# A change to a kernel

A Trainium2 kernel in raw Bass. Each change is traced through the code before it is run; then its result is given, and at the end why.

## The inputs

From the reference program:

~~~python
D_MODEL = 1024
BATCH = 1
SEQ = 512
DEPTH = 2
GRID_W = 64
CTX_LEN = 256
N_MIXERS = 2
CHUNK_A = 128
D_A = 2 * D_MODEL
GROUPS_A = 8
RET_HEADS = 4
RET_DK = D_MODEL // RET_HEADS
RET_DV = 2 * RET_DK
RET_CHUNK = 128
QK_W = RET_HEADS * RET_DK
V_W = RET_HEADS * RET_DV
B_IN_W = 2 * QK_W + 3 * V_W
ROPE_BASE = 10000.0
D_FF = 4 * D_MODEL
LN_EPS = 1e-5
DN_ALPHA = (2 * DEPTH) ** 0.25
DN_BETA = (8 * DEPTH) ** -0.25
N_A_LAYERS = (DEPTH + 1) // 2
N_B_LAYERS = DEPTH // 2
kernel_name = 'hybrid_gmlp_retention_deepnorm_dit'
_drawn_inputs = setup_inputs
def setup_inputs(seed: int = 0) -> dict:
    key = jax.random.key(seed)
    ks = jax.random.split(key, 26)
    f32 = jnp.float32
    def nrm(k, shape, scale=1.0):
        return jax.random.normal(k, shape, f32) * scale
    h_idx = jnp.arange(RET_HEADS, dtype=f32)
    decay_base = -(5.0 + h_idx) * jnp.log(2.0)
    return {
        'x': nrm(ks[0], (BATCH, SEQ, D_MODEL)),
        'c': nrm(ks[1], (BATCH, D_MODEL)),
        'ctx': nrm(ks[2], (BATCH, CTX_LEN, D_MODEL)),
        'c_ctx': nrm(ks[3], (D_MODEL,)),
        'ada_w': nrm(ks[4], (DEPTH, D_MODEL, 6 * D_MODEL), D_MODEL ** -0.5),
        'ada_b': nrm(ks[5], (DEPTH, 6 * D_MODEL), 0.02),
        'ln1_g': 1.0 + nrm(ks[6], (DEPTH, D_MODEL), 0.02),
        'ln1_b': nrm(ks[7], (DEPTH, D_MODEL), 0.02),
        'ln2_g': 1.0 + nrm(ks[8], (DEPTH, D_MODEL), 0.02),
        'ln2_b': nrm(ks[9], (DEPTH, D_MODEL), 0.02),
        'ffn_w1': nrm(ks[10], (DEPTH, D_MODEL, D_FF), D_MODEL ** -0.5),
        'ffn_w2': nrm(ks[11], (DEPTH, D_FF, D_MODEL), D_FF ** -0.5 * DN_BETA),
        'a_w_in': nrm(ks[12], (N_A_LAYERS, D_MODEL, 2 * D_A), D_MODEL ** -0.5),
        'a_b_in': nrm(ks[13], (N_A_LAYERS, 2 * D_A), 0.02),
        'a_ln_g': 1.0 + nrm(ks[14], (N_A_LAYERS, D_A), 0.02),
        'a_ln_b': nrm(ks[15], (N_A_LAYERS, D_A), 0.02),
        'a_w_s': nrm(ks[16], (N_A_LAYERS, GROUPS_A, CHUNK_A, CHUNK_A), CHUNK_A ** -0.5),
        'a_b_s': 1.0 + nrm(ks[17], (N_A_LAYERS, GROUPS_A, CHUNK_A), 0.02),
        'a_w_out': nrm(ks[18], (N_A_LAYERS, D_A, D_MODEL), D_A ** -0.5 * DN_BETA),
        'b_w_in': nrm(ks[19], (N_B_LAYERS, D_MODEL, B_IN_W), D_MODEL ** -0.5),
        'b_decay': jnp.broadcast_to(decay_base, (N_B_LAYERS, 2, RET_HEADS)) + nrm(ks[20], (N_B_LAYERS, 2, RET_HEADS), 0.05),
        'b_w_out': nrm(ks[21], (N_B_LAYERS, V_W, D_MODEL), V_W ** -0.5 * DN_BETA),
    }
def setup_inputs(seed=0):
    import zlib
    import numpy as np
    out = dict(_drawn_inputs(seed))
    spreads = {}
    factors = {'a_b_in': 8.0, 'a_ln_g': 8.0, 'a_ln_b': 8.0, 'a_b_s': 8.0}
    for name, (base, spread) in spreads.items():
        noise = np.random.default_rng([zlib.crc32(name.encode()), seed]).standard_normal(out[name].shape)
        drawn = base * np.exp(spread * noise) if base else spread * noise
        out[name] = jnp.asarray(drawn.astype(out[name].dtype))
    for name, factor in factors.items():
        out[name] = (out[name] * factor).astype(out[name].dtype)
    return out
~~~

## The kernel

This version passes the check below. Parts that the changes do not touch are left out, as marked.

~~~python
import math
from contextlib import ExitStack
import concourse.bass as bass
from concourse import mybir
F32 = mybir.dt.float32
F32R = mybir.dt.float32r
ACT = mybir.ActivationFunctionType
ALU = mybir.AluOpType
P = 128
D = 1024
KC = D // P
LAT, CTX = 4, 2
TILES0 = LAT + CTX
# ... lines 14 to 19 left out
HEADS, DK, DV = 4, 256, 512
CH = 4
PIECES_A = 2048 // 512
PIECES_F = 4096 // 512
UNIT = 1024
RAW, SPL = 4, 2
# ... lines 26 to 41 left out
def _blocks(order, unit, half1, swept, phase=None):
    out = []
    early = [(f"ln0.{kc}", ln_at(phase, 0, kc)[0], "AD"[kc % 2]) for kc in range(LN_EARLY[phase])] if phase else []
    if phase in ("ln0a", "ln0b"):
# ... lines 46 to 59 left out
def _mod(group, units, rows=None):
# ... lines 61 to 111 left out
GATES = [(1, 0, True), (6, 2, True), (5, 4, True), (3, 6, True), (7, 6, True), (2, 0, False), (4, 6, False)]
# ... lines 113 to 115 left out
    for q, b, _ in products:
# ... lines 117 to 128 left out
     dict(units=8, stage=2 * CH, full=2 * CH, add=2 * TILES0)),
    ("gmlpz", 1, _GMLP + _blocks(LN_ORDER["ln0a"], 4, HALF1["gmlpz"], TILES0 - 1, "ln0a"),
     dict(units=8, stage=2 * CH, full=2 * CH, add=2 * TILES0)),
# ... lines 132 to 135 left out
     dict(units=8, splits=CH + len(PRODUCTS0), stage=2 * CH, full=6, add=2 * TILES0)),
# ... lines 137 to 139 left out
     dict(units=20, splits=12 + 2 * len(GATES), stage=18, full=16, add=2 * LAT)),
# ... lines 141 to 145 left out
     dict(units=8, stage=CH, full=CH)),
# ... lines 147 to 159 left out
BASE = {}
_sum = dict.fromkeys(PER["v"], 0)
for _n in ORDER:
    BASE[_n] = dict(_sum)
# ... lines 164 to 166 left out
def count(kind, phase, i, j):
    return i * PER[phase][kind] + (BASE[phase][kind] + j + 1)
def before(kind, phase, i=0):
    return i * PER[phase][kind] + BASE[phase][kind]
def step_of(phase, i, label):
    return count("step", phase, i, [s[0] for s in STEPS[phase]].index(label))
# ... lines 173 to 175 left out
def drained(phase, i, label):
    steps = STEPS[phase]
    at = [s[0] for s in steps].index(label)
    who = steps[at][2]
    mine = [s[0] for s in steps if s[2] == who]
    for order in OTHER_ORDER.get(phase, ()):
        if label in order:
            first = min(mine.index(x) for x in order)
# ... lines 184 to 189 left out
def occupants(phase, i, label):
    steps = STEPS[phase]
    at = [s[0] for s in steps].index(label)
# ... lines 193 to 197 left out
    if not (isinstance(i, int) and i == 0) and not implied(phase, label):
        same = [s for s in steps if s[1] == bank][-1]
        who, value = drained(phase, i, same[0])
# ... lines 201 to 209 left out
def build(nc, w_units, mod0_units, mod1_units, xT_d, x_d, ctx_d, cols_d, cvec_d, wsT_d, bs_d, bv_d, ln_d, decay_d, dist_d, rope_d,
          small_d, out_d):
    keep = ExitStack()
    with keep:
        def sem(name):
            return keep.enter_context(nc.semaphore(name))
        def sb(name, shape, dt=F32, scope=keep):
            return scope.enter_context(nc.sbuf_tensor(name, shape, dt))
        hT_hi = sb("hT_hi", [P, KC, TOK0], F32R)
        hT_lo = sb("hT_lo", [P, KC, TOK0], F32R)
        raw = sb("raw", [P, RAW, UNIT])
# ... lines 221 to 224 left out
        stage = sb("stage", [P, 2, 512])
# ... lines 226 to 286 left out
        lnbc0 = sb("lnbc0", [P, 2, D], scope=at_norm)
# ... lines 288 to 315 left out
        gx21, gx22, gx11 = (sb(f"gx{x}", [P, UNIT], scope=at_gates) for x in ("21", "22", "11"))
# ... lines 317 to 336 left out
        w_in = [sem(f"w_in{s}") for s in range(RAW)]
# ... lines 338 to 347 left out
        t_base0 = [sem(f"t_base0_{x}") for x in range(4)]
        t_sum0 = [sem(f"t_sum0_{x}") for x in range(4)]
# ... lines 350 to 357 left out
        shifted0 = sem("shifted0")
# ... lines 359 to 369 left out
        mode_in = [[sem(f"mode_in{x}_{g}") for g in range(len(MOD_LOADS[x]))] for x in range(EIGHTHS)]
# ... lines 371 to 378 left out
        lo_done = sem("lo_done")
# ... lines 380 to 384 left out
        stage_lo = sem("stage_lo")
# ... lines 386 to 400 left out
        res_mul = sem("res_mul")
        res_base = sem("res_base")
        res_added = sem("res_added")
        lnbc_scaled = sem("lnbc_scaled")
# ... lines 405 to 419 left out
        mod_used = sem("mod_used")
        mod0_used = sem("mod0_used")
# ... lines 422 to 427 stand in the diff
        def res(t):
            return res_lat[:, t, :] if t < LAT else res_ctx[:, t - LAT, :]
        def gate_of(t):
            return gate_lat if t < LAT else gate_ctx
        def unit_in(phase, i, k):
            if phase in ("heads", "headz"):
                return head_unit_in(i + (HEADS - 1 if phase == "headz" else 0), k)
# ... lines 435 to 466 stand in the diff
              "headz": {OUT + 1 + n: xw1[n] for n in range(3)},
              "ffn1z": {0: [x[:, :] for x in in_scr], 1: (w_hi[:, 0, :], w_lo[:, 0, :]), 2: (w_hi[:, 1, :], w_lo[:, 1, :]),
                        3: [x[:, :] for x in in_v1], 4: [x[:, :] for x in in_scr], 5: xw1[0], 6: xw1[1], 7: xw1[2]},
              "ffn0a": {1: [x[:, :] for x in in_mod1], 2: [x[:, :] for x in in_s4]},
              "heads": {1: [x[:, :] for x in in_s4], 2: [x[:, :] for x in in_mod1]},
# ... lines 472 to 475 left out
        def halves_of(phase, k, i=0):
# ... lines 477 to 489 left out
        B11, B12, B22, B21 = range(4)
        T3, T1, T2, T4 = range(4)
        S3, S1, S2, S4 = range(4)
        BLOCK_RAW = {CH: B11, CH + 2: B21, CH + 6: B22}
        BLOCK_SUM = {CH + 1: T3, CH + 3: T4, CH + 4: T1, CH + 5: T2}
        UNIT_OF = (0, 2, 3, 1)
# ... lines 496 to 501 left out
        first, second = slice(0, KC // 2), slice(KC // 2, KC)
        t_first, t_second = slice(0, HALF0), slice(HALF0, TOK0)
        OPERANDS0 = {1: (hT_hi[:, first, t_first], hT_lo[:, first, t_first]), 6: (s2_hi, s2_lo), 5: (s1_hi, s1_lo), 3: (s4_hi, s4_lo),
                     7: (hT_hi[:, first, t_second], hT_lo[:, first, t_second]), 2: (hT_hi[:, second, t_first], hT_lo[:, second, t_first]),
                     4: (hT_hi[:, second, t_second], hT_lo[:, second, t_second])}
# ... lines 507 to 513 stand in the diff
        GATE_OPERANDS = {1: (hT_hi[:, first, g_first], hT_lo[:, first, g_first]),
                         6: (kcs(s_y[:, 0, :]), kcs(s_y[:, 1, :])), 5: (kcs(s_gs[:, 0, :]), kcs(s_gs[:, 1, :])),
                         3: (kcs(s_q[:, 0, :]), kcs(s_q[:, 1, :])), 7: (kcs(s_q[:, 0, :]), kcs(s_q[:, 1, :])),
# ... lines 517 to 562 left out
        def ln_stage(phase, m, w):
            if m < 2:
                return stage[:, m, 0:w]
            if phase == "ln1a":
                return ln_st1[:, m - 2, 0:w]
            return ln_st0[:, m - 2, 0:w]
# ... lines 569 to 575 stand in the diff
        BWD_AT = [1536, 2048, 1664, 1024]
        XN_V = PIECES_A * TILES0
        XN_BASE = {"ln0a": XN_V, "ln0b": XN_V + 5, "ln1a": XN_V + 10}
        NB_BASE = {"ln0a": 0, "ln0b": 5, "ln1a": 10}
        XL_BASE = {"ln0a": 0, "ln0b": 1, "ln1a": 2}
# ... lines 581 to 612 left out
        block = keep.enter_context(nc.Block())
        @block.sync
        def _(sp):
            def weights(u, i=0, per=0):
                if u >= RAW:
                    more = BASE["ffn1a"]["splits"] - BASE["ffn1a"]["units"] if u >= BASE["ffn1a"]["units"] else 0
                    sp.wait_ge(lo_done, i * per + (u - RAW + 1 + more))
                sp.dma_start(raw[:, u % RAW, :], w_units[i * per + u]).then_inc(w_in[u % RAW], 16)
            def mods_q(q, n):
                sp.wait_ge(pe_step, mod_done("v0", 0, 2 * (q - 2) + 1, n))
                s = KC * (q % 2) + n
                unit = mod0_units[KC * (q // 2) + n].rearrange("p (b h c) -> p b h c", b=2, h=2)[:, :, q % 2, :]
                sp.dma_start(mod_q[s].rearrange("p (b c) -> p b c", b=2), unit).then_inc(modq_in[s], 16)
# ... lines 626 to 745 left out
            def piece_loads(p):
                at, split = BASE["ffn0"]["units"] + 8 * p, before("splits", *piece0(p))
# ... lines 748 to 768 left out
                sp.wait_ge(t_sum0[T4], 16 * (p + 1))
# ... lines 770 to 806 left out
            def head_loads(h):
                phase, i = head_at(h)
                at, split = BASE["heads"]["units"] + 20 * h, before("splits", phase, i)
# ... lines 810 to 858 stand in the diff
            sp.wait_ge(pe_step, step_of("headz", 0, "ob0"))
            load_lnbc(lnbc1, 4)
            sp.wait_ge(dve_drain, drained("headz", 0, "down1.0")[1])
            load_gate(3, 1)
            def load_base(p, x):
                if p:
                    sp.wait_ge(lo_done, before("splits", "ffn1", p - 1) + T_SPLIT[x] + 1)
                sp.dma_start(wsum[:, x, :], w_units[BASE["ffn1"]["units"] + 8 * p + CH + UNIT_OF[T_BASE[x]]]).then_inc(t_base[x], 16)
            for u in range(at + 2, at + 6):
                weights(u)
            sp.wait_ge(pe_step, step_of("ffn1a", 0, "up3.0"))
# ... lines 870 to 873 left out
            for p in range(PIECES_F - 2):
                at, split = BASE["ffn1"]["units"] + 8 * p, before("splits", "ffn1", p)
# ... lines 876 to 878 left out
                for x in range(4):
                    sp.wait_ge(lo_done, split + x + 1)
                    load(at + 9 if x == B12 else at + CH + UNIT_OF[x], x)
                sp.wait_ge(lo_done, split + CH + 1)
# ... lines 883 to 885 left out
                sp.wait_ge(lo_done, split + CH + 3)
# ... lines 887 to 890 left out
                sp.wait_ge(lo_done, split + CH + NPROD)
                load(at + 10, B22)
            for k in range(CH):
                sp.wait_ge(lo_done, before("splits", "ffn1z") + k + 1)
# ... lines 895 to 908 left out
        def _(pe):
            def free(phase, i, label):
                for who, value in occupants(phase, i, label):
                    pe.wait_ge(DRAIN[who], value)
# ... lines 913 to 950 left out
            def down(phase, i, k0, tiles, a_hi, a_lo, ready, late=None, rows=None, columns=None, rows1=None, columns1=None):
                for half in range(2):
                    for q in range(2):
# ... lines 954 to 968 left out
                        if late and half == 0:
                            first, last_t = late[:-1], late[-1]
# ... lines 971 to 1091 left out
            def ln(phase, g, kcs):
                t0, t1 = LN_GROUPS[phase][g]
                if g == 0:
                    pe.wait_ge(xn_ready, XN_BASE[phase] + (t1 - t0))
                else:
                    pe.wait_ge(xn_ready, XN_BASE[phase] + LN_ACT[phase])
                    pe.wait_ge(xn_last, XL_BASE[phase] + len(LN_ORDER[phase]) - LN_ACT[phase])
                for kc in kcs:
                    free(ln_in(phase, g, kc), 0, f"ln{g}.{kc}")
                    b, at = ln_at(phase, g, kc)
                    for t in range(t0, t1):
                        last = nc.tensor.transpose(bank[b][:, at + (t - t0) * P:at + (t - t0 + 1) * P],
                                                   res(t)[:, kc * P:(kc + 1) * P], ident[:, :])
                    last.then_inc(pe_step, 1)
# ... lines 1106 to 1441 left out
            def ffn1(phase, p, first=False):
# ... lines 1443 to 1446 left out
                def ready(c, t):
                    if t == 0:
                        pe.wait_ge(stage_lo, count("stage", phase, p, c))
# ... lines 1450 to 1453 left out
            def strassen(p):
                for c in range(CH):
                    feature_unit("ffn1", p, c, [(f"up{c}.0", 0, TOKL)])
                for n, (q, b, opens) in enumerate(PRODUCTS):
                    pe.wait_ge(lo_done, before("splits", "ffn1", p) + CH + n + 1)
                    pe.wait_ge(stage_lo, count("stage", "ffn1", p, n))
# ... lines 1460 to 1477 left out
        @block.scalar
        def _(act):
            def split_hi(phase, i, k, used):
                if isinstance(i, int) and count("units", phase, i, k) > TOTAL["units"]:
                    return
# ... lines 1483 to 1490 stand in the diff
                    act.wait_ge(pe_step, used)
                nc.scalar.activation(halves_of(phase, k, i)[0], raw[:, s, :], ACT.Copy).then_inc(hi_done, 1)
            def stage_split(phase, i, j, out, width):
                q = BASE[phase]["stage"] + j
# ... lines 1495 to 1498 left out
            def used_unit(phase, i, k):
                return step_of(phase, i, UNIT_END[phase][k])
            def block_hi(p, n):
# ... lines 1502 to 1507 left out
                else:
                    s, value = unit_in("ffn1", p, CH + BLOCK_RAW[n] if n >= CH else n)
                    act.wait_ge(w_in[s], value)
# ... lines 1511 to 1513 left out
            def block0_hi(p, n):
                phase, i = piece0(p)
                if n in SUM0_OF:
                    act.wait_ge(t_sum0[SUM0_OF[n]], 16 * (p + 1))
                    src = wsum0[:, SLOT0[SUM0_OF[n]], :]
                else:
                    s, value = unit_in(phase, i, UNIT0_OF[n])
                    act.wait_ge(w_in[s], value)
# ... lines 1522 to 1527 left out
            def ffn0(p):
# ... lines 1529 to 1534 left out
                def relu(j):
                    act.wait_ge(pe_step, step_of(phase, i, f"q2.{j}"))
                    act.wait_ge(stage_lo, count("stage", phase, i, 4 + j) - 2)
# ... lines 1538 to 1622 left out
            def ln(phase):
                def normalise(n):
                    t = LN_ORDER[phase][n]
                    act.wait_ge(nbias_ready, NB_BASE[phase] + n + 1)
                    nc.scalar.activation(res(t), res(t), ACT.Identity, bias=nbias[:, n:n + 1], scale=rstd[:, t:t + 1])\
                        .then_inc(xn_ready, 1)
                for n in range(min(LN_ACT[phase], LAT)):
                    normalise(n)
                act.wait_ge(col_ready, COL_READY[phase])
                scale, shift = COLS[phase]
                for g, (t0, t1) in enumerate(LN_GROUPS[phase]):
                    v, w = (0 if t0 < LAT else 1), (t1 - t0) * P
                    for kc in range(0, KC, 2):
                        m = (KC * g + kc) // 2
                        odd = kc + 1
                        if m == 2 and LN_ACT[phase] > LAT:
                            normalise(LAT)
                        act.wait_ge(pe_step, step_of(ln_in(phase, g, odd), 0, f"ln{g}.{odd}"))
                        act.wait_ge(stage_lo, BASE[phase]["stage"])
                        b, at = ln_at(phase, g, kc)
                        nc.scalar.activation(ln_stage(phase, m, w), bank[b][:, at:at + w], ACT.Identity,
                                             bias=shift[:, kc, v:v + 1], scale=scale[:, kc, v:v + 1])\
                            .then_inc(act_drain, 1)
                        b, at = ln_at(phase, g, odd)
                        nc.scalar.activation(hT_hi[:, odd, t0 * P:t1 * P], bank[b][:, at:at + w], ACT.Identity,
                                             bias=shift[:, odd, v:v + 1], scale=scale[:, odd, v:v + 1])\
                            .then_inc(stage_hi, 1)
                        act.wait_ge(act_drain, drained(ln_in(phase, g, kc), 0, f"ln{g}.{kc}")[1])
                        nc.scalar.activation(hT_hi[:, kc, t0 * P:t1 * P], ln_stage(phase, m, w), ACT.Copy)\
                            .then_inc(stage_hi, 1)
                act.wait_ge(stage_lo, BASE[phase]["stage"] + 2 * KC)
# ... lines 1654 to 1790 left out
            def operand1_hi(n):
                _, src, out = SUMS1[n]
                act.wait_ge(s_sum0, 4 + n + 1)
                nc.scalar.activation(out[:, 0, :], src[:, :], ACT.Copy).then_inc(s_hi0, 1)
            def head(phase, i, h, first=False):
# ... lines 1796 to 1820 left out
                        .then_inc(exp_done, 1)
                for t in range(TILES0):
# ... lines 1823 to 1829 stand in the diff
                        .then_inc(act_drain, 1)
                def gate_split(n):
                    split_hi(phase, i, GATE + n, step_of(phase, i, f"s{TILES0 - 1}") if n < 4 else used_unit(phase, i, GATE + n - 4))
# ... lines 1833 to 1883 left out
                split_hi(phase, i, OUT, used_unit(phase, i, OUT - 2))
                gate(2, "g4.0")
                gate(3, "g4.1")
                if phase == "heads":
                    split_hi(phase, i, OUT + 1, used_unit(phase, i, OUT - 1))
# ... lines 1889 to 1903 stand in the diff
                        split_hi(phase, i, k, used_unit(phase, i, k - 2))
            head("heads", 0, 0, True)
            with nc.scalar.Fori(1, HEADS - 1) as h:
                head("heads", h, h)
            head("headz", 0, HEADS - 1)
# ... lines 1909 to 1917 left out
            def scale_part(t, c, step):
                act.wait_ge(end_step, step)
                act.wait_ge(rstd_ready, BASE_STAT["ln1b"] + t + 1)
                nc.scalar.activation(res(t)[:, c], res(t)[:, c], ACT.Copy, scale=rstd[:, t:t + 1]).then_inc(scaled, 1)
# ... lines 1922 to 1934 left out
        def _(dve):
# ... lines 1936 to 1940 left out
            def split_lo(phase, i, k):
                if isinstance(i, int) and count("units", phase, i, k) > TOTAL["units"]:
                    return
                dve.wait_ge(hi_done, count("splits", phase, i, k))
                s, _ = unit_in(phase, i, k)
                hi, lo = halves_of(phase, k, i)
                tt(lo, raw[:, s, :], f32(hi), ALU.subtract).then_inc(lo_done, 1)
            def stage_lo_part(phase, i, j, out, hi, width):
# ... lines 1949 to 1953 left out
                tt(out, src, f32(hi), ALU.subtract).then_inc(stage_lo, 1)
            def stage_slot(phase, i, j, width):
# ... lines 1956 to 1958 left out
                dve.wait_ge(stage_lo, count("stage", phase, i, j) - 2)
# ... lines 1960 to 2028 left out
                e = BASE[phase]["add"] + half * tiles + t
                dve.wait_ge(pe_step, step_of(phase, i, f"down{half}.{t}"))
                if not (isinstance(i, int) and e + i * PER[phase]["add"] < 2):
                    dve.wait_ge(res_added, count("add", phase, i, half * tiles + t) - 2)
# ... lines 2033 to 2242 left out
            def gate_sum(a, half, done):
                dve.wait_ge(dve_drain, drained("ffn1", PIECES_F - 3, "q3.1")[1])
                if done:
                    dve.wait_ge(combined[a - 1], 16)
                g = gate_lat[:, half * 512:(half + 1) * 512].unsqueeze(1).to_broadcast([P, 2, 512])
                if a == NEG21:
                    stt(whole(a), whole(a), -1.0, g, ALU.mult, ALU.mult).then_inc(fold_mul, 1)
                else:
                    tt(whole(a), whole(a), g, ALU.mult).then_inc(fold_mul, 1)
# ... lines 2252 to 2508 left out
            def mod_product(n):
# ... lines 2510 to 2515 left out
                unit = mod1[:, n % SLOTS_M1, :]
# ... lines 2517 to 2534 left out
            def gate_unit(k):
                slot, value = unit_in("ffn1z", 0, k)
                dve.wait_ge(w_in[slot], value)
                half = (k - CH) // 2
                w = raw[:, slot, :].rearrange("p (a b) -> p a b", a=2)
                tt(w, w, gate_lat[:, half * 512:(half + 1) * 512].unsqueeze(1).to_broadcast([P, 2, 512]), ALU.mult)\
                    .then_inc(gated, 1)
# ... lines 2542 to 2548 left out
            def ffn(phase, i, groups, width, a_hi, a_lo, tiles):
                for c in range(CH):
# ... lines 2551 to 2570 left out
                    if phase == "ffn0a":
                        if c == 0:
                            dve.wait_ge(stage_lo, before("stage", "ffn0a"))
                            dve.wait_ge(lnbc_scaled, 1)
# ... lines 2575 to 2580 left out
                        for t in ((0,), (1, 2), (3, 4), (5,))[c]:
                            tt(res(t), res(t), lnbc0[:, 0, :], ALU.mult).then_inc(res_mul, 1)
# ... lines 2583 to 2587 left out
                if phase == "ffn0a":
# ... lines 2589 to 2604 left out
                    dve.wait_ge(shifted0, 16 * TILES0)
# ... lines 2606 to 2622 left out
            down_blocks("ffn0z", "ln0b", lambda: mod1_columns("ffn0z", 0))
            ln_split("ln0b", {1: lambda: second_half("ffn0z", 5, "ln0b")}, {2: lambda: normalise("ln0b", 5)})
            dve.wait_ge(act_drain, before("A", "heads"))
            dve.wait_ge(gate_in, 80)
            dve.wait_ge(rope_in, 16)
# ... lines 2628 to 2633 stand in the diff
                _, src, out = SUMS1[n]
                dve.wait_ge(s_hi0, 4 + n + 1)
                tt(out[:, 1, :], src[:, :], f32(out[:, 0, :]), ALU.subtract).then_inc(s_lo0, 1)
            def head(phase, i, h, first=False):
# ... lines 2638 to 2654 left out
                if not first:
                    split_lo(phase, i, 2)
                split_lo(phase, i, 3)
# ... lines 2658 to 2684 stand in the diff
                    dve.wait_ge(s_sum0, 4 + 3)
                    tt(kcs(gx22[:, :]), kcs(gx11[:, :]), f32(hT_hi[:, second, g_first]), ALU.add).then_inc(x_whole, 1)
# ... lines 2687 to 2778 left out
                def y_low(t):
                    dve.wait_ge(psum_hi, h * 10 + (TILES0 + LAT - t))
                    tt(act_lo1[:, :, t * P:(t + 1) * P], bank[4 + t][:, :].rearrange("p (a b) -> p a b", a=CH),
                       f32(act_hi1[:, :, t * P:(t + 1) * P]), ALU.subtract).then_inc(dve_drain, 1)
                for n, t in enumerate(reversed(range(LAT))):
# ... lines 2784 to 2796 left out
                    if t == 0:
                        y_low(1)
                    dve.wait_ge(rstd_ready, h * 8 + (BASE_STAT["heads"] + LAT + n + 1))
# ... lines 2800 to 2812 stand in the diff
            head("heads", 0, 0, True)
            with nc.vector.Fori(1, HEADS - 1) as h:
                head("heads", h, h)
            columns("ln1a", 1, 3, 4, 4, 1)
# ... lines 2817 to 2819 left out
            dve.wait_ge(act_drain, before("A", "ffn1a"))
# ... lines 2821 to 2827 left out
        def _(pool):
            gt = nc.gpsimd.tensor_tensor
            def power(phase, i, n, s):
                done = BASE_STAT[phase] + n + 1
                if not isinstance(i, int) or i:
                    done = i * 8 + done
                pool.wait_ge(var_ready, done)
                gt(rstd[:, s:s + 1], veps[:, s:s + 1], mhalf, ALU.pow).then_inc(rstd_ready, 1)
            def add_one(phase, i, half, t, tiles):
# ... lines 2837 to 2839 left out
                if e >= 2 * tiles or not isinstance(i, int):
                    pool.wait_ge(res_added, count("add", phase, i, j) - 2 * tiles)
                r = res(t)[:, half * 512:(half + 1) * 512]
                gt(r, r, gy[:, e % 2, :], ALU.add).then_inc(res_added, 1)
# ... lines 2844 to 2847 left out
            def add_blocks(phase, ln_phase, adds):
                order = LN_ORDER[ln_phase]
                def add_block(j):
# ... lines 2851 to 2855 left out
                    gt(r, r, gy[:, e % 2, :], ALU.add).then_inc(res_added, 1)
                for j in range(adds):
                    if j == 2 * LAT + 2:
                        power(ln_phase, 0, LAT, order[LAT])
                    add_block(j)
# ... lines 2861 to 2876 stand in the diff
                for h in range(2):
                    for t in range(tiles):
                        c = slice(h * 512, (h + 1) * 512)
                        gt(res(t)[:, c], res(t)[:, c], lnbc[:, 0, c], ALU.mult).then_inc(res_mul, 1)
            def weight_sum0(p, x):
                out = wsum0[:, SLOT0[x], :]
                if x == T4:
                    phase, i = piece0(p)
                    pool.wait_ge(lo_done, count("splits", phase, i, 1))
                    s, value = unit_in(phase, i, B21)
                    pool.wait_ge(w_in[s], value)
                    other = raw[:, s, :]
                else:
                    pool.wait_ge(t_base0[x], 16 * (p + 1))
                    if x == T2:
                        pool.wait_ge(t_sum0[T1], 16 * (p + 1))
                        other = wsum0[:, SLOT0[T1], :]
# ... lines 2894 to 2902 stand in the diff
                for t in range(TILES0):
                    pool.wait_ge(dve_drain, drained(phase, i, f"down{half}.{t}")[1])
                    nc.gpsimd.dma_start(res(t)[:, half * 512:(half + 1) * 512], gy_slots[t], accum_op=ALU.add)\
# ... lines 2906 to 2910 left out
            for t in range(TILES0):
                nc.gpsimd.tensor_scalar(res(t), res(t), ALPHA, None, ALU.mult).then_inc(res_base, 1)
            pool.wait_ge(pool_const, 2)
            for t in range(TILES0):
                power("v", 0, t, t)
            pool.wait_ge(res_base, BASE_RES["ln0a"])
            for phase, i in A_PIECES[:-1]:
                add(phase, i, TILES0)
# ... lines 2919 to 2925 stand in the diff
            add0(-1, 1)
            for p in range(PIECES_F - 1):
                weight_sum0(p, T4)
                if p < PIECES_F - 2:
                    for x in (T1, T3, T2):
                        weight_sum0(p + 1, x)
                    add0(p, 0)
                    add0(p, 1)
# ... lines 2934 to 2962 stand in the diff
            for h in range(HEADS - 1):
                head_sums(h)
                add("heads", h, LAT)
            head_sums(HEADS - 1)
            pool.wait_ge(y_step, 8 * HEADS)
            add_blocks("headz", "ln1a", 2 * LAT)
            ln_scale("ln1a", 2, lnbc1, LAT)
            pool.wait_ge(res_mul, BASE_MUL["ln1b"])
            nc.gpsimd.memset(acc[:, :, :, :], 0.0).then_inc(acc_zero, 1)
            def shift_by_dma():
                pool.wait_ge(res_added, before("add", "ffn1"))
                for t in range(LAT):
                    nc.gpsimd.dma_start(res(t), lnbc1[:, 1, :], accum_op=ALU.add).then_inc(shifted, 16)
            def weight_sum(p, x):
                pool.wait_ge(t_base[x], 16 * (p + 1))
                if x == T2:
                    pool.wait_ge(t_sum[T1], 16 * (p + 1))
                if x == T4:
                    pool.wait_ge(t_sum[T2], 16 * (p + 1))
                at = BASE["ffn1"]["units"] + 8 * p + CH
                other = (w_units[at + UNIT_OF[B22]], w_units[at + UNIT_OF[B12]], wsum[:, T1, :], wsum[:, T2, :])[x]
                nc.gpsimd.dma_start(wsum[:, x, :], other, accum_op=ALU.add).then_inc(t_sum[x], 16)
# ... lines 2985 to 2994 left out
            pool.wait_ge(dve_drain, drained("ffn1", PIECES_F - 3, "q3.1")[1])
            for a in (1, 3, 2):
                nc.gpsimd.dma_start(acc[:, a, :, :], acc[:, 4, :, :], accum_op=ALU.add).then_inc(combined[a - 1], 16)
# ... lines 2998 to 3020 left out
def kernel(**inputs):
# ... lines 3022 to 3036 left out
    def units():
        w_in, w_out = a["a_w_in"][0], a["a_w_out"][0]
# ... lines 3039 to 3043 left out
        w_in, w_out = a["b_w_in"][0], a["b_w_out"][0]
# ... lines 3045 to 3092 left out
~~~

## The check

Each version is built for the chip and then run in the instruction-level simulator with its race detector on. The run must end, and the outputs must be finite and agree with the reference within bounds. A version can fail by a data race, a semaphore race, a deadlock, NaN or inf, wrong values, a read of memory that it has not written, or a refusal by the build. The simulator fills memory that was never written with NaN and refuses most reads of bytes that still belong to an earlier tile. The race detector takes semaphore waits and drains, with what follows from them, as order. Queue order serves between TensorE's matmuls and transposes, except in the row-tile case below; on another engine it does not order a compute instruction's write after an earlier compute instruction's read, whatever the distance. It also counts as data races, when nothing orders them, two engines on one PSUM bank and 32-partition quadrant, reads included; two matmuls from different row tiles of one tiling mode into one bank and quadrant; and two Pool instructions in which different Q7 cores both read or both write the same 16 partitions, the cores being counted from each operand's start partition. A wait on an engine's compute instruction covers its earlier compute instructions. Most reads of SBUF or PSUM bytes last written under another tensor's name are refused, padding included.

## Change 1, to the kernel above

~~~diff
--- before.py
+++ after.py
@@ -422,6 +422,7 @@
         modg_in = [sem(f"modg_in{s}") for s in range(SLOTS_G)]
         COLS = {"ln0a": (colS, colB), "ln0b": (colS, colB), "ln1a": (colS1, colB1)}
         rows_d = nc.dram_tensor("gate_rows_d", (4, 2, D), F32).ap()
+        weight_sums_d = nc.dram_tensor("weight_sums_d", (HEADS, 4, 2, P, UNIT), F32).ap()
         sums_d = nc.dram_tensor("sums_d", (4, P, 2, UNIT), F32).ap()
         DRAIN = {"A": act_drain, "D": dve_drain}
         N_CONST = 16 * 2
@@ -435,32 +436,24 @@
             u = BASE[phase]["units"] + k
             value = 16 * (u // RAW + 1) + i * (16 * PER[phase]["units"] // RAW)
             if ORDER.index(phase) > ORDER.index("headz"):
-                value += 16 * HEADS * (HEAD_LOADS.count(u % RAW) - 20 // RAW)
+                value += 16 * HEADS * (HEAD_SLOTS.count(u % RAW) - 20 // RAW)
             if u % RAW == 1:
                 value -= 16 * (i if phase == "ffn1" else PIECES_F - 2 if phase == "ffn1z" else 0)
                 if ORDER.index(phase) >= ORDER.index("ffn0"):
                     value -= 16 * (i + k // CH if phase == "ffn0" else PIECES_F - 2 + k // CH if phase == "ffn0z" else PIECES_F - 1)
             return u % RAW, value
         N_HEAD = 12 + 2 * len(GATES)
-        HEAD_SLOTS = [0, 1, 2, 3] * 2 + [0, 1, 2, 3, 0, 1, 2, 3, 0, 1, 0, 1, 2, 3] + [0, 1, 2, 3]
+        HEAD_SLOTS = [0, 1, 2, 3] * 2 + [n % RAW for n in range(2 * len(GATES) + 4)]
         GATE = 8
         OUT = GATE + 2 * len(GATES)
-        HEAD_SUMS = {GATE + 2 * n + j: {6: 2, 5: 1, 7: 1, 4: 3}[q] for n, (q, _, _) in enumerate(GATES) if q in (6, 5, 7, 4) for j in range(2)}
-        HEAD_LOADS = [-1 if n in HEAD_SUMS else slot for n, slot in enumerate(HEAD_SLOTS)]
-        BASES0, SUMS0 = [PIECES_F - 1, PIECES_F - 1, PIECES_F - 1, 0], PIECES_F - 1
-        SUMS_HEAD = [sum(x for n, x in HEAD_SUMS.items() if HEAD_SLOTS[n] == slot) for slot in range(RAW)]
         def head_unit_in(h, k):
             n = k % N_HEAD
             slot = HEAD_SLOTS[n]
-            value = 16 * (BASE["heads"]["units"] // RAW + HEAD_LOADS[:n + 1].count(slot))
-            value += 16 * HEAD_LOADS.count(slot) * (k // N_HEAD)
+            value = 16 * (BASE["heads"]["units"] // RAW + HEAD_SLOTS[:n + 1].count(slot))
+            value += 16 * HEAD_SLOTS.count(slot) * (k // N_HEAD)
             if slot == 1:
                 value -= 16 * (PIECES_F - 1)
-            return slot, h * (16 * HEAD_LOADS.count(slot)) + value
-        def head_sum_in(h, k):
-            slot = HEAD_SLOTS[k]
-            value = SUMS0 + sum(x for n, x in HEAD_SUMS.items() if n <= k and HEAD_SLOTS[n] == slot)
-            return t_sum0[slot], h * (16 * SUMS_HEAD[slot]) + 16 * value
+            return slot, h * (16 * HEAD_SLOTS.count(slot)) + value
         xw0 = [(xw0_hi[:, n, :], xw0_lo[:, n, :]) for n in range(3)]
         xw1 = [(xw1_hi[:, n, :], xw1_lo[:, n, :]) for n in range(3)]
         XW = {"gmlpz": {5 + n: xw0[n] for n in range(3)}, "ffn0z": {8 + n: xw0[n] for n in range(3)},
@@ -507,7 +500,11 @@
         SLO = {5: 1, 7: 2, 6: 3, 3: 4}
         RESULTS0 = [(0, 0), (1, 0), (0, 1), (1, 1), (2, 0), (3, 0), (2, 1), (3, 1)]
         gy_slots = [rbuf[:, 0, :], rbuf[:, 1, :], gy[:, 0, :], gy[:, 1, :], stage[:, 0, :], stage[:, 1, :]]
-        GATE_UNITS = {"B11": (12, 13), "B21": (14, 15), "B12": (8, 9), "B22": (10, 11)}
+        GATE_UNITS = {"B11": 12, "B21": 14, "B12": 8, "B22": 10}
+        BASES0 = {T3: PIECES_F - 1, T1: PIECES_F - 1, T2: PIECES_F - 1, T4: 0}
+        SUMS0 = PIECES_F - 1
+        GATE_WEIGHT_SUM = {6: T2, 5: T1, 7: T3, 4: T4}
+        GATE_BLOCK = {1: "B11", 3: "B22", 2: "B21"}
         g_first, g_second = slice(0, 2 * P), slice(2 * P, TOKL)
         def kcs(ap):
             return ap.rearrange("p (k t) -> p k t", k=KC // 2)
@@ -569,7 +566,7 @@
         def mod_done(phase, i, g, n):
             return step_of(phase, i, f"rows{g}" if n == KC - 1 else f"mod{g}.{n}")
         BASE_RES = {"start": 0, "ln0a": TILES0, "ln0b": TILES0, "ln1a": TILES0 + LAT}
-        BASE_MUL = {"ln0a": 0, "ln0b": TILES0, "ln1a": TILES0 + 2 * LAT, "ln1b": TILES0 + 4 * LAT}
+        BASE_MUL = {"ln0a": 0, "ln0b": TILES0, "ln1a": TILES0 + LAT, "ln1b": TILES0 + 3 * LAT}
         BASE_STAT = {"v": 0, "ln0a": TILES0, "ln0b": 2 * TILES0, "heads": 3 * TILES0,
                      "ln1a": 3 * TILES0 + 8 * HEADS, "ln1b": 3 * TILES0 + 8 * HEADS + LAT}
         FWD_AT = [1024, 1536, 1920, 2176]
@@ -810,49 +807,59 @@
                 def plain(k, n, slot):
                     sp.wait_ge(lo_done, split + n + 1)
                     load(at + k, slot)
-                def base(k, n, slot):
-                    sp.wait_ge(lo_done, split + n + 1)
-                    sp.dma_start(raw[:, slot, :], w_units[at + k]).then_inc(t_base0[slot], 16)
+                def base(x, block):
+                    k = at + GATE_UNITS[block]
+                    sp.dma_start(weight_sums_d[h, x], w_units[k:k + 2]).then_inc(t_base0[x], 16)
+                def gate_unit(n):
+                    sp.wait_ge(lo_done, split + (GATE + n - 4) + 1)
+                    q = GATES[n // 2][0]
+                    if q in GATE_WEIGHT_SUM:
+                        x = GATE_WEIGHT_SUM[q]
+                        sp.wait_ge(t_sum0[x], 16 * (SUMS0 + h + 1))
+                        unit = weight_sums_d[h, x, n % 2]
+                    else:
+                        unit = w_units[at + GATE_UNITS[GATE_BLOCK[q]] + n % 2]
+                    sp.dma_start(raw[:, n % RAW, :], unit).then_inc(w_in[n % RAW], 16)
                 def sum_out(x, tile):
                     sp.wait_ge(s_lo0, 4 + SUMS1_AT[x])
                     sp.dma_start(sums_d[x], tile[:, :, :].bitcast(F32)).then_inc(s_out, 16)
                 def sum_in(x, tile):
                     sp.dma_start(tile[:, :, :].bitcast(F32), sums_d[x]).then_inc(s_in[x], 16)
+                base(T1, "B11")
+                base(T2, "B22")
                 for n in range(RAW):
                     plain(4 + n, n, n)
+                base(T3, "B12")
+                base(T4, "B21")
                 if h:
                     sp.wait_ge(pe_step, step_of(*head_at(h - 1), "y0"))
                     sum_in(S2, s_y)
                     sum_in(S1, s_gs)
-                for n in range(2):
-                    plain(GATE_UNITS["B11"][n], 4 + n, n)
-                base(GATE_UNITS["B12"][0], 6, 2)
+                gate_unit(0)
+                gate_unit(1)
+                gate_unit(2)
                 if not h:
                     sum_out(S1, s_gs)
-                base(GATE_UNITS["B12"][1], 7, 3)
+                gate_unit(3)
                 if not h:
                     sum_out(S3, s_pa[S3])
                     sum_out(S2, s_y)
                     sum_out(S4, s_pa[S4])
-                for n in range(2):
-                    base(GATE_UNITS["B12"][n], GATE + n, n)
+                gate_unit(4)
+                gate_unit(5)
                 sp.wait_ge(s_out, 64)
                 sp.wait_ge(pe_step, step_of(phase, i, f"s{TILES0 - 1}"))
                 sum_in(S4, s_q)
-                for n in range(2):
-                    plain(GATE_UNITS["B22"][n], GATE + 2 + n, 2 + n)
-                for n in range(2):
-                    base(GATE_UNITS["B12"][n], GATE + 4 + n, n)
-                for n in range(2):
-                    base(GATE_UNITS["B12"][n], GATE + 6 + n, 2 + n)
-                for n in range(2):
-                    plain(GATE_UNITS["B21"][n], GATE + 8 + n, n)
+                for n in range(6, 14):
+                    gate_unit(n)
+                plain(16, GATE + 10, 2)
                 sp.wait_ge(pe_step, step_of(phase, i, "g3.1"))
                 sum_in(S3, s_q)
+                plain(17, GATE + 11, 3)
+                plain(18, GATE + 12, 0)
+                plain(19, GATE + 13, 1)
                 for n in range(RAW):
-                    plain(16 + n, GATE + 10 + n, n)
-                for n in range(RAW):
-                    plain(20 + n, OUT + n, n)
+                    plain(20 + (n + 2) % RAW, OUT + n, (n + 2) % RAW)
             for h in range(HEADS):
                 head_loads(h)
             at = BASE["ffn1a"]["units"] + 2
@@ -1483,8 +1490,6 @@
                 s, value = unit_in(phase, i, k)
                 if phase == "ffn1z" and k >= CH:
                     act.wait_ge(gated, k - CH + 1)
-                elif phase in ("heads", "headz") and k in HEAD_SUMS:
-                    act.wait_ge(*head_sum_in(i + (HEADS - 1 if phase == "headz" else 0), k))
                 else:
                     act.wait_ge(w_in[s], value)
                 if used is not None:
@@ -1823,7 +1828,7 @@
                     act.wait_ge(pe_step, step_of(phase, i, f"v{t}"))
                     nc.scalar.activation(v_hi[:, t, :], bank[t][:, :], ACT.Copy).then_inc(psum_hi, 1)
                 split_hi(phase, i, GATE + 1, used_unit(phase, i, 7))
-                act.wait_ge(res_base, BASE_RES["ln0b"] + LAT)
+                act.wait_ge(shifted0, 16 * (TILES0 + LAT))
                 for t in range(TILES0):
                     act.wait_ge(pe_step, step_of(phase, i, f"s{t}"))
                     nc.scalar.activation(scr[:, t, :], bank[[6, 7, 4, 5, 6, 7][t]][:, :], ACT.Copy)\
@@ -1889,15 +1894,14 @@
                 else:
                     for k in range(OUT + 1, OUT + 4):
                         split_hi(phase, i, k, step_of(phase, i, "g2.1"))
-                    split_hi("ffn1a", 0, 0, used_unit(phase, i, OUT - 1))
                 for t in reversed(range(LAT)):
                     act.wait_ge(pe_step, step_of(phase, i, f"y{t}"))
                     nc.scalar.activation(act_hi1[:, :, t * P:(t + 1) * P],
                                          bank[4 + t][:, :].rearrange("p (a b) -> p a b", a=CH), ACT.Copy)\
                         .then_inc(psum_hi, 1)
-                    if phase == "headz" and t == 1:
-                        split_hi("ffn1a", 0, 1, step_of(phase, i, "ob0"))
                 if phase == "headz":
+                    split_hi("ffn1a", 0, 0, used_unit(phase, i, OUT - 1))
+                    split_hi("ffn1a", 0, 1, step_of(phase, i, "ob0"))
                     split_hi("ffn1a", 0, 2, None)
                 if phase == "heads":
                     for k in range(OUT + 2, OUT + 6):
@@ -2628,6 +2632,8 @@
             dve.wait_ge(dec_in, 32)
             dve.wait_ge(lg_dve, 6)
             first_k = first
+            def scale_residual(t):
+                tt(res(t), res(t), lnbc0[:, 0, :], ALU.mult).then_inc(res_mul, 1)
             def operand1_sum(out, a, b):
                 tt(out[:, :], a[:, :], b[:, :], ALU.subtract).then_inc(s_sum0, 1)
             def operand1_lo(n):
@@ -2658,27 +2664,35 @@
                 rotate(0, ("q0", 4), ("q1", 5), 1.0, 0, 0)
                 for d in range(2):
                     stage_lo_part(phase, i, d, q_lo[:, d, :], q_hi[:, d, :], TOKL)
+                if first:
+                    dve.wait_ge(lnbc_scaled, 2)
+                    dve.wait_ge(stage_lo, before("stage", "heads"))
+                    scale_residual(0)
                 split_lo(phase, i, 4)
                 for d in range(2):
                     dve.wait_ge(pe_step, step_of(phase, i, f"kc{d}"))
                     ts(stage_slot(phase, i, 2 + d, CTX * P), bank[2 + d][:, 0:CTX * P], DK ** -0.5, None, ALU.mult)\
                         .then_inc(dve_drain, 1)
                     stage_lo_part(phase, i, 2 + d, k_lo[:, d, TOKL:TOK0], k_hi[:, d, TOKL:TOK0], CTX * P)
+                if first:
+                    scale_residual(1)
                 split_lo(phase, i, 5)
+                if first:
+                    scale_residual(2)
+                    scale_residual(3)
                 rotate(1, ("k0", 6), ("k1", 7), DK ** -0.5, 4, 2)
                 for d in range(2):
                     stage_lo_part(phase, i, 4 + d, k_lo[:, d, 0:TOKL], k_hi[:, d, 0:TOKL], TOKL)
                 if first:
-                    dve.wait_ge(stage_lo, before("stage", "heads"))
-                    dve.wait_ge(res_base, BASE_RES["ln0b"] + LAT)
+                    dve.wait_ge(shifted0, 16 * (TILES0 + LAT))
                     whole_operand(kcs(gx21[:, :]), first_k, g_second)
                     whole_operand(kcs(gx22[:, :]), second, g_second)
                     whole_operand(kcs(gx11[:, :]), first_k, g_first)
                     dve.wait_ge(x_whole, 7)
                     operand1_sum(gx22, gx21, gx22)
-                    operand1_sum(gx21, gx11, gx21)
                 split_lo(phase, i, 6)
                 if first:
+                    operand1_sum(gx21, gx11, gx21)
                     operand1_lo(0)
                     operand1_lo(1)
                     operand1_sum(gx11, gx22, gx11)
@@ -2800,13 +2814,12 @@
                     dve.wait_ge(dve_drain, drained(phase, i, f"ob{t}")[1])
                     stt(y[:, t, :], rbuf[:, n % 2, :], rstd[:, 4 + t:5 + t], y[:, t, :], ALU.mult, ALU.add)\
                         .then_inc(y_step, 1)
-                    if phase == "headz" and t == 3:
-                        split_lo(phase, i, OUT + 2)
-                        split_lo(phase, i, OUT + 3)
-                        split_lo("ffn1a", 0, 0)
+                y_low(0)
                 if phase == "headz":
+                    split_lo(phase, i, OUT + 2)
+                    split_lo(phase, i, OUT + 3)
+                    split_lo("ffn1a", 0, 0)
                     split_lo("ffn1a", 0, 1)
-                y_low(0)
                 if phase == "heads":
                     down(phase, i, OUT, LAT)
                     split_lo(phase, i, OUT + 5)
@@ -2861,16 +2874,6 @@
                     if j in range(2, 2 * LAT + 2, 2):
                         power(ln_phase, 0, j // 2 - 1, order[j // 2 - 1])
                 power(ln_phase, 0, len(order) - 1, order[-1])
-            def ln(phase, k, lnbc, tiles):
-                pool.wait_ge(lnbc_scaled, k + 1)
-                pool.wait_ge(stage_lo, before("stage", phase) + 2 * KC)
-                for t in range(tiles):
-                    for h in range(2):
-                        c = slice(h * 512, (h + 1) * 512)
-                        gt(res(t)[:, c], res(t)[:, c], lnbc[:, 0, c], ALU.mult).then_inc(res_mul, 1)
-                        pool.wait_ge(res_mul, BASE_MUL[phase] + 2 * t + h + 1)
-                        last = gt(res(t)[:, c], res(t)[:, c], lnbc[:, 1, c], ALU.add)
-                    last.then_inc(res_base, 1)
             def ln_scale(phase, k, lnbc, tiles):
                 pool.wait_ge(lnbc_scaled, k + 1)
                 pool.wait_ge(stage_lo, before("stage", phase) + 2 * KC)
@@ -2894,9 +2897,9 @@
                     else:
                         out, other = two(out), up_block(p, B22 if x == T3 else B12)
                 nc.gpsimd.dma_start(out, other, accum_op=ALU.add).then_inc(t_sum0[x], 16)
-            def shift_by_dma0():
-                for t in range(TILES0):
-                    pool.wait_ge(res_mul, BASE_MUL["ln0a"] + t + 1)
+            def shift_by_dma0(phase, tiles):
+                for t in range(tiles):
+                    pool.wait_ge(res_mul, BASE_MUL[phase] + t + 1)
                     nc.gpsimd.dma_start(res(t), lnbc0[:, 1, :], accum_op=ALU.add).then_inc(shifted0, 16)
             def add0(p, half):
                 phase, i = piece0(p) if p >= 0 else ("ffn0a", 0)
@@ -2919,7 +2922,7 @@
             add_blocks("gmlpz", "ln0a", 2 * TILES0)
             weight_sum0(0, T1)
             weight_sum0(0, T2)
-            shift_by_dma0()
+            shift_by_dma0("ln0a", TILES0)
             pool.wait_ge(shifted0, 16 * TILES0)
             add0(-1, 0)
             weight_sum0(0, T3)
@@ -2934,29 +2937,24 @@
             for t in range(TILES0):
                 pool.wait_ge(gy_added[t], 16 * 2 * (PIECES_F - 1))
             add_blocks("ffn0z", "ln0b", 2 * TILES0)
-            ln("ln0b", 1, lnbc0, LAT)
-            pool.wait_ge(res_base, BASE_RES["ln1a"])
-            def gate_sum(h, slot, blocks, bases, parts=0, only=None):
+            shift_by_dma0("ln0b", LAT)
+            pool.wait_ge(shifted0, 16 * (TILES0 + LAT))
+            def gate_sum(h, x):
                 at = BASE["heads"]["units"] + 20 * h
-                for n, block in enumerate(blocks):
-                    if only is not None and n not in only:
-                        continue
-                    for j in range(2):
-                        if n:
-                            pool.wait_ge(t_sum0[slot + j], 16 * (SUMS0 + SUMS_HEAD[slot + j] * h + parts + n))
-                        else:
-                            pool.wait_ge(t_base0[slot + j], 16 * (BASES0[slot + j] + 2 * h + bases))
-                        nc.gpsimd.dma_start(raw[:, slot + j, :], w_units[at + GATE_UNITS[block][j]], accum_op=ALU.add)\
-                            .then_inc(t_sum0[slot + j], 16)
+                pool.wait_ge(t_base0[x], 16 * (BASES0[x] + h + 1))
+                if x in (T2, T4):
+                    y = T1 if x == T2 else T2
+                    pool.wait_ge(t_sum0[y], 16 * (SUMS0 + h + 1))
+                    other = weight_sums_d[h, y]
+                else:
+                    k = at + GATE_UNITS["B12" if x == T1 else "B22"]
+                    other = w_units[k:k + 2]
+                nc.gpsimd.dma_start(weight_sums_d[h, x], other, accum_op=ALU.add, max_dma_last_dim=8192)\
+                    .then_inc(t_sum0[x], 16)
             def head_sums(h):
-                gate_sum(h, 2, ["B11", "B22"], 1)
-                gate_sum(h, 0, ["B11"], 1)
-                gate_sum(h, 0, ["B22"], 2)
-                gate_sum(h, 2, ["B11", "B22", "B21"], 2, 2, (0, 1))
-                for t in range(2):
-                    power("heads", h, t, t)
-                gate_sum(h, 2, ["B11", "B22", "B21"], 2, 2, (2,))
-                for t in range(2, LAT):
+                for x in (T1, T2, T3, T4):
+                    gate_sum(h, x)
+                for t in range(LAT):
                     power("heads", h, t, t)
                 for n, t in enumerate(reversed(range(LAT))):
                     power("heads", h, LAT + n, 4 + t)
~~~

### Trace

1. The hunks, in order.
- New DRAM tensor `weight_sums_d` (HEADS, 4, 2, P, UNIT).
- `unit_in` and `head_unit_in` count `HEAD_SLOTS`. The gate and out units rotate as n % 4. `HEAD_SUMS`, `HEAD_LOADS` and `head_sum_in` go.
- `GATE_UNITS` holds first indices. `BASES0` becomes a dict keyed by T1 to T4. `GATE_WEIGHT_SUM` and `GATE_BLOCK` are new.
- `BASE_MUL` for ln1a and ln1b falls by LAT.
- sync `head_loads`: bases go DRAM to DRAM, and `gate_unit` loads raw slots.
- scalar: the sum wait in `split_hi` goes, the `scr` guard becomes `shifted0`, and the ffn1a splits move behind the y loop.
- vector: `scale_residual` on tiles 0 to 3, guard `shifted0`, one `operand1_sum` moved, headz low splits moved.
- gpsimd: `ln` goes, `shift_by_dma0` takes a phase, and `gate_sum` accumulates in DRAM.

2. Weight algebra. T3, T1, T2, T4 are 0, 1, 2, 3. Before, product 6 was B12+B11+B22, 5 was B12+B11, 7 was B12+B22, and 4 was all four with B21 last. Now T1 = B11+B12, T2 = B22+T1, T3 = B12+B22, T4 = B21+T2. `GATE_WEIGHT_SUM = {6: T2, 5: T1, 7: T3, 4: T4}` gives the same sums. Products 1, 3 and 2 take B11, B22 and B21 plainly, as before. Values close.

3. Slots and `w_in` counts. `HEAD_SLOTS` is eight entries plus n % 4 for 18, so 26 = `N_HEAD`. Slots 0 and 1 occur 7 times, slots 2 and 3 occur 6. Loads per head: units 4 to 7 one per slot; 14 gate units as 4, 4, 3, 3; units 16 to 19 one each; units 20 to 23 one each. That totals 7, 7, 6, 6 and agrees. `GATE+10` sits in slot 2, and `plain(16, GATE + 10, 2)` reloads it; 17, 18, 19 go to 3, 0, 1, which are the slots of OUT+1 to OUT+3. The last loop, n = 0, waits for OUT+0 in slot 2 and loads unit 22, the next head's unit 2, which that head reads in slot 2; n = 3 puts unit 21 in slot 1. Each load follows the `lo_done` of the split that used its slot: gate 0 waits for split 4, gate 13 for GATE+9. Later phases add `16 * HEADS * (count - 5)`, the same rule. Closed.

4. DRAM order. For head 0, `base(T1, "B11")` raises `t_base0[1]` from 16*7 to 16*8, and `pool.wait_ge(t_base0[x], 16 * (BASES0[x] + h + 1))` asks 16*8. T4 had no bases, so 16 is right. T2 waits for T1's sum before reading it, and T4 waits for T2's. `gate_unit(2)` waits `t_sum0[T2]` at 16*8 before reading. Seven sums precede on each semaphore: T4 for p = 0 to 6, and the others for piece 0 and then p+1 = 1 to 6. Each block is written whole by the base under the same tensor name, so no unwritten byte is read.

5. Could increments of two heads mix on one semaphore? A head's four sums are all awaited by sync in `gate_unit` (T2 at 2, T1 at 4, T3 at 8, T4 at 12) before the next head's bases are issued, and each sum waits for its own base. So head h+1 cannot feed a wait of head h. At head 0 the bases T1 and T2 carry no wait of their own; sync has already passed `sp.wait_ge(t_sum0[T4], 16 * (p + 1))` in the ffn0 loads. The remaining tail of those loads is left out.

6. Legality of the DRAM accumulate. The Trainium skill's DMA page requires accumulating DMAs to come from GpSimd, which they do, and warns of another access to the bytes in flight; the completion waits of step 4 cover that. That page gives the accumulate unit a maximum of 2048 elements; `max_dma_last_dim=8192` would match it as bytes. The unit of the argument is not visible. Shapes agree: both sides are [2, P, UNIT] fp32.

7. Residual scaling. `scale_residual` waits `lnbc_scaled` 2 and `stage_lo` before heads. The latter means every ln0b split is finished, hence the transposes that read `res(t)`. Increments 7 to 10 of `res_mul` meet `BASE_MUL["ln0b"] + t + 1` = 6+t+1. Pool then adds `lnbc0[:, 1, :]`, and `shifted0` reaches 160. ln1a starts at 10 and its eight increments reach 18 = `TILES0 + 3 * LAT`. Who raises `lnbc_scaled` the second time is left out; the removed Pool code needed the same value.

8. Does the gx or `scr` memory get written while `lnbc0` is still read? Vector waits 160 before `whole_operand`, and scalar waits 160 before `scr`. 160 implies all four DMAs landed, and each was issued after its multiply. `add("heads", 0, LAT)` follows Pool's own wait for 160. Closed by `dve.wait_ge(shifted0, 16 * (TILES0 + LAT))` and the same wait on scalar.

9. Deadlock around the shift. Pool needs tiles 0 to 3 scaled; vector scales 3 after split 5, whose unit sync loads after split 1. Scalar's 160 wait stands after its high splits up to GATE+1, whose loads need only low splits 4 and 5. Neither needs Pool's weight sums. Pool then needs the four bases, T3 and T4 issued after low splits 0 to 3, and all before sync's first `t_sum0` wait. No cycle. Later, Pool reaches head_sums(1) after head 0's adds; those need out weights that sync loaded in head 0.

10. `plain(16, GATE + 10, 2)` now stands before the `g3.1` wait and `sum_in(S3, s_q)`. Could low split GATE+10 need product 7, which needs S3? The high split waits only for `used_unit(GATE + 6)`, a unit of product 3. Vector's place for that low split relative to a drain of product 7 is in the omitted lines. No printed line makes the cycle.

11. `operand1_sum(gx21, ...)` moves behind `split_lo(phase, i, 6)`. If scalar wanted that sum before high split 6, a cycle would arise; the scalar order is left out. The operands are not rewritten in between: gx11 is overwritten only by the later sum.

12. headz tail. ffn1a unit 0 now arrives after OUT+2, so scalar splits it after the y loop. Vector does `y_low(0)`, then OUT+2, OUT+3, ffn1a 0 and 1. OUT+1 to OUT+3 high splits need GATE+11 to GATE+13 and the `g2.1` step, as before. Sync loads unit 20 after low OUT+2, scalar then splits it, vector follows: a chain, no cycle. `hi_done` and `lo_done` keep their orders. PE would have to want OUT+2 before y0 to lock; heads already splits OUT+2 after its y loop.

13. Weighing. No certain fault emerges. The riskiest new access is the read of `weight_sums_d` into raw, closed by `sp.wait_ge(t_sum0[x], 16 * (SUMS0 + h + 1))`. The residual risk is a deadlock through the orders of steps 10 to 12, next a builder refusal over the DRAM accumulate. The forecast is a pass.

Verdict before the run: it passes the check (chance of passing: 75 in 100).

### Result

The version passed the check. It also gave the right result on a Trainium2 chip.

## Why change 1 passed

A near version deadlocked:

~~~text
DeadlockException: Deadlock detected!
simulate(): machine quiescent with 23 timeline(s) still parked — deadlock:
  core 0 I-13650: parked on SemWait { wait: SyncWait { sync_type: semaphore, id: 100, ant_name: Some("w_in0"), wait_mode: sem_ge_imm, wait_value: Some(912), wait_reg: None }, receive_overhead_ns: 4 }
  core 0 I-17882: parked on SemWait { wait: SyncWait { sync_type: semaphore, id: 235, ant_name: Some("psum_hi"), wait_mode: sem_ge_imm, wait_value: Some(37), wait_reg: None }, receive_overhead_ns: 7 }
[cut]
~~~

From that version to this one:

~~~diff
--- before.py
+++ after.py
@@ -1895,5 +1895,4 @@
                     for k in range(OUT + 1, OUT + 4):
                         split_hi(phase, i, k, step_of(phase, i, "g2.1"))
-                    split_hi("ffn1a", 0, 0, used_unit(phase, i, OUT - 1))
                 for t in reversed(range(LAT)):
                     act.wait_ge(pe_step, step_of(phase, i, f"y{t}"))
@@ -1901,7 +1900,7 @@
                                          bank[4 + t][:, :].rearrange("p (a b) -> p a b", a=CH), ACT.Copy)\
                         .then_inc(psum_hi, 1)
-                    if phase == "headz" and t == 1:
-                        split_hi("ffn1a", 0, 1, step_of(phase, i, "ob0"))
                 if phase == "headz":
+                    split_hi("ffn1a", 0, 0, used_unit(phase, i, OUT - 1))
+                    split_hi("ffn1a", 0, 1, step_of(phase, i, "ob0"))
                     split_hi("ffn1a", 0, 2, None)
                 if phase == "heads":
~~~

The place most likely to break is the scalar tail of `headz`. `plain(20 + (n + 2) % RAW, OUT + n, (n + 2) % RAW)` loads unit 20, which is ffn1a's unit 0, into slot 0 at n = 2, so sync first waits for the low split of OUT+2. On vector that split follows `y_low(0)`. `y_low` waits on `psum_hi`, which scalar raises in its y loop. Scalar must therefore finish that loop before it waits for ffn1a's unit 0, and `split_hi("ffn1a", 0, 0, used_unit(phase, i, OUT - 1))` now stands after it.

The near version had this call before the loop. Scalar likely parked there, on `w_in0` at 912. `psum_hi` at 37 is 3*10 + (6 + 4 - 3), the value of `y_low(3)` for the last head, so vector likely parked there. Sync could not load, vector could not reach the low split of OUT+2, and scalar could not raise `psum_hi`: a cycle.

Unit 1 has the same shape: it needs the low split of OUT+3, so its old place at t == 1 would have locked against `y_low(0)` (not run alone). The rule, from the code and the message, is that each engine's waits block its later instructions.

The trace in hindsight. Step 12 decided it: ffn1a's unit 0 "now arrives after OUT+2, so scalar splits it after the y loop", which is the order whose absence deadlocked the near version. Steps 10 and 11 rested on left-out vector and scalar orders, step 5 on the unprinted tail of the ffn0 loads, step 7 on who raises `lnbc_scaled`, and step 6 on the unit of `max_dma_last_dim`. The pass settles that the build accepts the DRAM accumulate and that no cycle or race was met there; the chip's right result was reported separately. Step 12 did not trace the individual `psum_hi` values that tie `y_low` to the y loop.

To carry over. When a change rotates the slots of streamed weights, recompute which low split frees each prefetched unit, and check that the engine awaiting that unit has already raised every semaphore the path to that split needs.
